# A change to a kernel

A Trainium2 kernel in raw Bass. Each change is traced through the code before it is run; then its result is given, and at the end why.

## The inputs

From the reference program:

~~~python
D_MODEL = 1024
BATCH = 1
SEQ = 256
DEPTH = 2
N_MIXERS = 2
RET_QK_DIM = 256
RET_HEADS = D_MODEL // RET_QK_DIM
RET_V_DIM = 2 * RET_QK_DIM
RET_QK = RET_HEADS * RET_QK_DIM
RET_V = RET_HEADS * RET_V_DIM
RET_CHUNK = 128
ROPE_BASE = 10000.0
DILATED_PAIRS = ((128, 1), (512, 4), (2048, 16))
ATT_GROUPS = 3
ATT_HEAD_DIM = 64
ATT_HEADS = D_MODEL // ATT_HEAD_DIM
ATT_GROUP_W = ATT_HEADS * ATT_HEAD_DIM
BAND_BLOCK = 128
NUM_BUCKETS = 32
MAX_DISTANCE = 2048
D_FF = ((8 * D_MODEL + 3 * 256 - 1) // (3 * 256)) * 256
DEEPNORM_ALPHA = (2 * DEPTH) ** 0.25
DEEPNORM_BETA = (8 * DEPTH) ** -0.25
LN_EPS = 1e-5
GN_EPS = 1e-5
D_MIX = D_MODEL
ATT_HEADS_2 = 8
ATT_HD = 64
D_ATT = ATT_HEADS_2 * ATT_HD
D_CONV = 256
CONV_GROUPS = 4
CONV_K = 31
D_RNN = 256
RNN_BLOCKS = 4
RNN_BD = D_RNN // RNN_BLOCKS
RNN_CONV_K = 4
RG_C = 8.0
Q_BLOCK = 128
EPS = 1e-6
Q0, Q1 = 0, D_ATT
K0, K1 = Q1, Q1 + D_ATT
V0, V1 = K1, K1 + D_ATT
F0, F1 = V1, V1 + ATT_HEADS_2
R0, R1 = C1, C1 + D_RNN
def setup_inputs(seed=0):
    out = dict(first_inputs(seed))
    for name, value in second_inputs(seed + 1).items():
        if name != "x":
            out[name + "_2"] = value
    return out
def setup_inputs(seed=0):
    import zlib
    import numpy as np
    out = dict(_drawn_inputs(seed))
    spreads = {}
    factors = {'rel_bias': 2.99,
     'norm1_g_2': 4.299,
     'conv_dw_b_2': 11.632,
     'conv_ln_g_2': 42.876,
     'conv_ln_b_2': 44.051,
     'rg_conv_b_2': 2.8,
     'rg_b_r_2': 24.07,
     'rg_b_i_2': 8.0,
     'norm2_g_2': 29.693,
     'final_g_2': 35.296}
    for name, (base, spread) in spreads.items():
        noise = np.random.default_rng([zlib.crc32(name.encode()), seed]).standard_normal(out[name].shape)
        drawn = base * np.exp(spread * noise) if base else spread * noise
        out[name] = __import__('jax').numpy.asarray(drawn.astype(out[name].dtype))
    for name, factor in factors.items():
        out[name] = (out[name] * factor).astype(out[name].dtype)
    return out
~~~

## The kernel

This version passes the check below. Parts that the changes do not touch are left out, as marked.

~~~python
from contextlib import ExitStack
import numpy as np
import concourse.bass as bass
from concourse import mybir
F32 = mybir.dt.float32
F32R = mybir.dt.float32r
U32 = mybir.dt.uint32
ACT = mybir.ActivationFunctionType
ALU = mybir.AluOpType
AX = mybir.AxisListType.X
P = 128
T = 256
D = 1024
DB = D // P
TILE = 1024
NC_T = T // P
# ... lines 17 to 54 left out
NCONST = 656
# ... lines 56 to 61 left out
NVEC = 276
def build(nc, stream, x_in, consts, ret_c, att_c, vecs, rg_w, keys, scratch, out):
    with ExitStack() as ctx:
        def sb(name, cols, dt=F32):
            return ctx.enter_context(nc.sbuf_tensor(name, [P, *cols], dt))
        def sem(name):
            return ctx.enter_context(nc.semaphore(name))
        arena = sb("arena", [32768])
        xr = sb("xr", [NC_T, D])
        xs = sb("xs", [DB, 2, T], F32R)
        xh, xl = xs[:, :, 0, :], xs[:, :, 1, :]
        with nc.sbuf_tensor("raw", [P, 4, TILE], F32) as raw:
            pass
        low = sb("wl", [4, DB, P], F32R)
        wl = [low[:, i, :, :] for i in range(4)]
        wh = [sb(f"wh{i}", [DB, P], F32R) for i in range(4)]
        mh, ml = sb("mh", [4, T], F32R), sb("ml", [4, T], F32R)
        cst = sb("cst", [NCONST])
        vec = sb("vec", [NVEC])
# ... lines 81 to 87 left out
        ps = ctx.enter_context(nc.psum_tensor("ps", [P, 8, 512], F32))
        ps_a, ps_t, ps_x = ps[:, 0:4, :], ps[:, 4:6, :], ps[:, 6:8, :]
        acc = ps_a.rearrange("p a (b t) -> p (a b) t", b=2)
# ... lines 91 to 100 left out
        ident, ones = cst[:, C_ID:C_ID + P], cst[:, C_ONE:C_ONE + P]
        flip, tri = cst[:, C_J:C_J + P], cst[:, C_MASK:C_MASK + P]
        iota, iota16 = cst[:, C_IOTA:C_IOTA + P], cst[:, C_I16:C_I16 + 16]
        zc, squares = ar(0, NC_T, D), ar(2048, D)
        ln_rows = ar(3072, 2, D)
        by_rstd, nst = ar(5120, NC_T, P), ar(5376, NC_T, 8)
        vec_rows = ar(6144, P)
        acc_rows = ps_a.rearrange("p (c h) n -> p c h n", c=NC_T)
        xr_halves = xr[:, :, :].rearrange("p c (h n) -> p c h n", h=2)
        zT = [ps[:, bank, at:at + T] for bank, at in
# ... lines 111 to 113 left out
        qk, vt, sg = ar(12288, 16, T), ar(16384, NC_T, RH * RV), ar(20480, RVB, T)
# ... lines 115 to 118 left out
        aq, ak, av = ar(8192, 24, T), ar(14336, 24, T), ar(20480, NC_T, G3 * D)
# ... lines 120 to 125 left out
        scores_at = [[ps[:, 3 * n:3 * n + 3, :].rearrange("p a b -> p (a b)")[:, 768 * s:768 * (s + 1)].rearrange(
# ... lines 127 to 131 left out
        ao = ar(0, DB, T)
        ast = ar(2048, 2, 8)
        q2, k2, v2 = ar(8192, 4, T), ar(9216, 4, T), ar(10240, NC_T, 512)
# ... lines 135 to 143 left out
        p2, o2 = ar(22144, 2, 384), ar(23296, DB, T)
# ... lines 145 to 147 left out
        sc = ar(28672, NC_T * H2, 2, P)
# ... lines 149 to 158 left out
        ee, ge = pick_part(0, 2, NC_T * H2, 16), pick_part(512, NC_T * H2, 16)
# ... lines 160 to 163 left out
        gd = pick_part(2176, 2, NC_T * H2)
        e1T, e2T, gT = (pickT[:, m, :] for m in range(3))
        oh = [t.rearrange("p a (b n) -> p (a b) n", b=2) for t in (mh, ml)]
        gated = [pick_part(512 * n, 4, P) for n in range(3)]
        raw_hid = [pick_part(1536 + T * n, T) for n in range(2)]
        hid = ar(0, NK, T)
        o_rows = ar(8192, NC_T, D)
# ... lines 171 to 177 stand in the diff
        n_acc0, n_half, n_row, n_mu, n_zc, n_std, n_by, n_turned, n_hi, n_lo, n_up = (
            sem(f"norm_{s}") for s in "first_chunk second_chunk_half residual mean centred std diagonal turned "
            "hi lo updated".split())
        rows_in_vec, rows_copied, rows_stored, ln_in = (
            sem(f"norm_rows_{s}") for s in "turned copied stored loaded".split())
        rope_mm, rope_done = sem("rope_mm"), sem("rope_done")
        r_s, r_sd, r_y, r_yg, r_sq, r_var, r_std, r_out = (
            sem(f"ret_{s}") for s in "scores decayed y gated squares var std out".split())
        f_mid = sem("ffn_mid")
        silu_done, q_scaled = sem("silu_of_sums_done"), sem("att_queries_scaled")
        b_vec, b_vecc, b_store = sem("bias_vec"), sem("bias_vec_copied"), sem("bias_stored")
        b_in = [sem(f"bias_in{n}") for n in range(4)]
        a_shared, a_s1 = sem("att_scores_bank_shared"), sem("att_scores1")
        a_s, a_b, a_m1, a_m, a_e, a_p, a_t, a_tc, a_o, a_oc, a_hi, a_lo = (
            sem(f"att_{s}") for s in "scores biased max1 max exp probs turned turned_copied out out_copied hi lo".split())
        z_done, cum_done = sem("forget_z"), sem("forget_cum")
        z_abs, z_ln = sem("forget_abs"), sem("forget_ln")
        cv_y, cv_mean, cv_cen, cv_sq, cv_var, cv_std, cv_n, cv_o = (
            sem(f"conv_{s}") for s in "y mean centred squares var std normed out".split())
        k_in = [sem(f"keys_in{j}") for j in range(4)]
        bd_in, xc_done, rg_mm, rg_sig, rates_in, rg_exp, rg_m2, rg_mult, rg_o = (
            sem(s) for s in "bd_in rnn_x rnn_mm rnn_sigmoid rnn_rates rnn_exp rnn_m2 rnn_mult rnn_out".split())
        sp_abs, sp_exp = sem("rate_abs"), sem("rate_exp")
        mask_in, rows_in = sem("mask_rounded"), sem("head_rows_in")
        cv_hi, cv_lo, rg_hi, rg_lo = sem("conv_hi"), sem("conv_lo"), sem("rnn_hi"), sem("rnn_lo")
        p_s, p_sc, pick_step, p_exp, p_e, p_t, p_tc = (
            sem(s) for s in "peer_scores peer_scores_copied peer_pick_step peer_exp "
            "peer_picked peer_turned peer_turned_copied".split())
        g_hot, g_gated = sem("peer_onehots"), sem("peer_gated_rows")
        g_mm, g_mul = sem("peer_gates"), sem("peer_weighted")
        g_put, g_late = sem("peer_gates_put"), sem("peer_late_weighted")
        o_ready, o_stored = sem("out_ready"), sem("out_stored")
        block = ctx.enter_context(nc.Block())
        NORMS = [("ln", "acc", V_LNG, V_LNB), ("ln", "acc", V_LNG + 8, V_LNB + 8),
                 ("ln", "acc", V_LNG + 16, V_LNB + 16), ("ln", "acc", V_LNG + 24, V_LNB + 24),
                 ("rms", None, V_N1, None), ("rms", "acc", V_N2, None),
                 ("rms", "acc", V_N1 + 8, None), ("rms", "acc", V_N2 + 8, None),
                 ("rms", "acc", V_FIN, None)]
        split_before = [8 * sum(j not in (3, 8) for j in range(k)) for k in range(10)]
        ln_before = [sum(m == "ln" for m, *_ in NORMS[:k]) for k in range(10)]
        acc_before = [sum(src == "acc" for _, src, _, _ in NORMS[:k]) for k in range(10)]
        row_before = [3 * sum(src is not None for _, src, _, _ in NORMS[:k]) for k in range(10)]
        def acc_tiles(k):
# ... lines 221 to 226 stand in the diff
                sp.dma_start(raw[:, slot, :], stream[bass.ds(g, 1), :, :].rearrange("a p n -> p (a n)")) \
                    .then_inc(raw_ready[slot], 16)
            def rows_behind(b):
                n = b - START["att"]
# ... lines 231 to 236 left out
                if h == 0 and g == 0:
                    sp.wait_ge(b_store, 16)
                    sp.wait_ge(n_up, 4)
                if h >= 4:
                    sp.wait_ge(a_b, h - 3)
                sp.dma_start(bs[h % 4][:, g, :], bass.AP(
                    scratch.tensor, (g * AH + h) * 384, [[1, P], [1, T]])).then_inc(b_in[h % 4], 16)
            def one_by_one(first, sources):
                for b, g in enumerate(sources, first):
                    sp.wait_ge(mm_done, b - 3)
                    load(b % 4, g)
                    rows_behind(b)
            def in_order(first, end):
                a, z = (first + 3) // 4, end // 4
                one_by_one(first, range(first, 4 * a))
                with sp.Fori(a, z) as i:
                    for s in range(4):
                        sp.wait_ge(mm_done, i * 4 + (s - 3))
                        load(s, i * 4 + s)
                one_by_one(4 * z, range(4 * z, end))
            def in_parts(first, parts):
# ... lines 258 to 265 stand in the diff
                    rows_behind(b)
            def value_parts(g, count):
                return [(g + j // 4 * 4, j % 4) for j in range(count)]
            def out_parts(g, order):
                return [(g + 4 * h, part) for part in order for h in range(2)]
# ... lines 271 to 277 left out
            for p in range(1, DB):
# ... lines 279 to 286 left out
                in_parts(g + 21, out_parts(g + 21, B_PARTS))
                in_order(g + 29, end)
            for n, (c, a, z) in enumerate(OUT_PIECES):
                sp.wait_ge(o_ready, n + 1)
                sp.dma_start(out[c * P:(c + 1) * P, a:z], o_rows[:, c, a:z]).then_inc(o_stored, 16)
# ... lines 292 to 298 stand in the diff
            def gains(k, first=None):
                for n in range(8):
                    if first is not None:
                        pool.wait_ge(mm_done, first + 3 * n)
                    pool.dma_start(ln_rows[:, n // 4, n % 4 * T:(n % 4 + 1) * T],
# ... lines 304 to 310 left out
            pool.dma_start(ac[0:33, :], att_c).then_inc(attc_in, 16)
# ... lines 312 to 334 left out
        def _(act):
# ... lines 336 to 341 left out
            def hi(b, i=None, body=0):
                if i is None and b >= TILES:
                    return
                n = 0 if i is None else i
                act.wait_ge(raw_ready[b % 4], 16 * (b // 4 + 1) + n * (4 * body))
                if b >= 4:
                    act.wait_ge(mm_done, (b - 3) + n * body)
                A(wh[b % 4][:, :, :], raw[:, b % 4, :].rearrange("p (a b) -> p a b", a=DB), ACT.Copy) \
                    .then_inc(w_hi, 1)
            def evacuate(g, e, dst, func=ACT.Copy, i=None, body=0, ebody=0, scale=1.0, bias=None,
# ... lines 352 to 355 left out
                if back:
                    src = src.rearrange("p (c t) -> p c t", c=NC_T)[:, :, ::-1]
                    dst = dst.rearrange("p (c t) -> p c t", c=NC_T)
                kw = {} if bias is None else {"bias": bias}
                A(dst, src, func, scale=scale, **kw).then_inc(evac, 1)
            def run(g0, e0, count, dst, **kw):
                func = kw.get("func", ACT.Copy)
                with act.Fori(0, count // 4) as i:
                    if func != ACT.Copy:
                        A(unused, ones[:, 0:1], func)
                    for j in range(4):
                        hi(g0 + j + 2, i, 4)
# ... lines 368 to 371 left out
            def values(g0, n0, count, dst):
                for m in range(count):
                    hi(g0 + m + 2)
                    if m % 4 == 3:
                        n = m // 4
                        act.wait_ge(mm_done, g0 + m + 1)
                        A(dst[:, 0, 512 * n:512 * (n + 1)], ps_a[:, 2 * ((n0 + n) % 2), :], ACT.Copy) \
                            .then_inc(v_rows[0], 1)
            def one(ap, n):
                return ap[:, bass.ds(n, 1), :].rearrange("p a b -> p (a b)")
            def pair_hi(src, u, i=None, step=0, tile=0, body=0):
# ... lines 383 to 386 left out
                A(mh[:, s:s + 2, :], src, ACT.Copy).then_inc(m_hi, 1)
            def norm(k, nxt=None, before=0, after=0):
                kind, source, gain, bias = NORMS[k]
                eps = vec[:, V_EPS1:V_EPS1 + 1] if kind == "ln" else vec[:, V_EPS2:V_EPS2 + 1]
                for n in range(before):
                    hi(nxt + n)
                A(unused, ones[:, 0:1], ACT.Sqrt)
                for c in range(NC_T):
                    if kind == "ln":
                        act.wait_ge(n_mu, 2 * ln_before[k] + c + 1)
                        link(A(squares, xr[:, c, :], ACT.Square, accum_out=nst[:, c, 2:3], bias=nst[:, c, 1:2]))
                    elif source is None:
                        act.wait_ge(n_up, 2 * ln_before[k - 1] + c + 1)
                        link(A(squares, xr[:, c, :], ACT.Square, accum_out=nst[:, c, 2:3]))
                    elif c == 0:
                        act.wait_ge(n_row, row_before[k] + 1)
                        link(A(squares, xr[:, c, :], ACT.Square, accum_out=nst[:, c, 2:3]))
# ... lines 404 to 411 left out
                    if c == 0 and k == 4:
                        hi(nxt + 1)
                for n in range(before, before + after):
                    hi(nxt + n)
                if k in (3, 8):
                    return
                for b in range(DB):
                    act.wait_ge(n_turned, split_before[k] + b + 1)
                    if kind == "ln":
# ... lines 421 to 438 stand in the diff
                    act.wait_ge(mm_done, m + 1)
                    link(A(v, ps_a[:, 2 * (h % 2), :], ACT.Copy, accum_out=nst[:, 0, 0:1]))
                    link(A(nst[:, 0, 1:2], nst[:, 0, 0:1], ACT.Copy, scale=-1.0 / RV))
                    A(v, v, ACT.Identity, bias=nst[:, 0, 1:2]).then_inc(v_rows[0], 1)
                    act.wait_ge(v_rows[0], h + 1)
            with act.Fori(0, 4) as i:
                for j in range(4):
                    hi(RET_QK + j + 2, i, 4)
            def ret_square(h):
# ... lines 448 to 450 left out
                A(rsq, acc[:, 4 * (h % 2):4 * (h % 2) + 4, :], ACT.Square).then_inc(r_sq, 1)
            def ret_std(h):
                act.wait_ge(r_var, h + 1)
                A(rstat[:, h % 2, 0, :], ps_x[:, 1, 0:T], ACT.Sqrt, bias=vec[:, V_EPS1:V_EPS1 + 1],
                  scale=1.0 / RV).then_inc(r_std, 1)
            for n in range(16):
                hi(RET_G + n + 2)
# ... lines 458 to 466 left out
            for j in range(12):
                hi(RET_O + j + 2)
# ... lines 469 to 472 left out
            for j in range(12, 14):
                hi(RET_O + j + 2)
            norm(0, START["ffn0"], 1, 1)
            def ffn(k):
                name = f"ffn{k}"
                g0, e0, u0 = START[name], EV[name], PAIR[name]
                def a_tiles(g, e, u, i=None):
                    for j in range(4):
                        hi(g + j + 2, i, 12)
# ... lines 482 to 487 left out
                for j in range(2):
                    hi(g0 + j + 2)
                for j in range(2):
                    silu_of_sum(e0 + j, j, fg[:, 0, j * T:(j + 1) * T])
                for j in range(2, 4):
                    hi(g0 + j + 2)
                pair(0, g0)
                with act.Fori(0, (FU - 1) // 2) as i:
                    A(unused, ones[:, 0:1], ACT.Silu)
                    for v in range(2):
                        b = g0 + 4 + 6 * v
                        a_tiles(b, e0 + 4 + 4 * v, v + 1, i)
                        hi(b + 4 + 2, i, 12)
                        pair(v + 1, b, i)
                        hi(b + 5 + 2, i, 12)
# ... lines 503 to 505 left out
            def att_tile(p, i):
                g, m = g0 + (24 + 6 * p if p else 0) + i, 8 * (i // 2) + p
                for b in range(g + 2, g + 3) if p or i > 1 else range(g + 2, g + 4 - 2 * i):
                    hi(b)
                if i % 2 == 0:
                    act.wait_ge(evac, e0 + 6 * p + i + 1)
                    A(aq[:, m, :].rearrange("p (c t) -> p c t", c=NC_T),
                      sums[:, i // 2 % 2, :].rearrange("p (c t) -> p c t", c=NC_T)[:, :, ::-1],
                      ACT.Copy, scale=HD ** -0.5).then_inc(q_scaled, 1)
            for i in range(6):
                att_tile(0, i)
                if i == 3:
                    act.wait_ge(b_vec, 1)
                    for g in range(G3):
                        A(bv[0:AH, g, :], ps_a[0:AH, g, 0:384], ACT.Copy).then_inc(b_vecc, 1)
            values(g0 + 6, 4, 24, av)
# ... lines 522 to 530 left out
            def turned(h):
                dst = turned_at[h % 2]
                act.wait_ge(a_t, h + 1)
                A(dst[:, 0:512], ps[:, turn_bank(h), :], ACT.Copy).then_inc(a_tc, 1)
                A(dst[:, 512:1024], ps[:, 6, :], ACT.Copy).then_inc(a_tc, 1)
                A(dst[:, 1024:1152], ps[:, 7, 0:P], ACT.Copy).then_inc(a_tc, 1)
            def outs(p):
                act.wait_ge(a_o, 2 * p + 2)
                A(ao[:, p, :].rearrange("p (c t) -> p c t", c=NC_T),
                  ps[:, 7, T:2 * T].rearrange("p (c t) -> p c t", c=NC_T)[:, :, ::-1], ACT.Copy).then_inc(a_oc, 2)
            def outs_hi(p):
                act.wait_ge(a_oc, 2 * p + 2)
                A((mh if p < 4 else xh)[:, p, :], ao[:, p, :], ACT.Copy).then_inc(a_hi, 1)
            for p in range(1, DB):
# ... lines 545 to 564 left out
            hi(g0 + 74)
            turned(13)
            hi(g0 + 75)
# ... lines 568 to 573 left out
            hi(g0 + 76)
            hi(g0 + 77)
            turned(14)
            hi(g0 + 78)
            turned(15)
            hi(g0 + 79)
# ... lines 580 to 585 left out
            for k in range(2):
                g0, e0 = START[f"b{k}"], EV[f"b{k}"]
                dsts = [(fz[0:H2, 0, :], ACT.Identity, {"bias": vec[0:H2, V_BF + k:V_BF + k + 1], "rows": H2})]
# ... lines 589 to 605 left out
                def turned2(h):
                    act.wait_ge(a_t, n0 + h + 1)
                    A(p2T[h % 2], ps_x[:, 0, 0:384], ACT.Copy).then_inc(a_tc, 1)
                def out2(j):
                    act.wait_ge(a_o, n0 + 2 * j + 2)
                    A(o2[:, j, :], ps_x[:, 1, 0:T], ACT.Copy).then_inc(a_oc, 2)
                def heads_hi(j):
                    act.wait_ge(a_oc, n0 + 2 * j + 2)
                    A((mh[:, 1 + j, :] if j < 3 else xh[:, 3, :]), o2[:, j, :], ACT.Copy).then_inc(a_hi, 1)
                for p in range(27):
# ... lines 616 to 620 left out
                    if p == 1:
                        A(ident_r, ident, ACT.Copy).then_inc(mask_in, 1)
                        A(tri_r, tri, ACT.Copy).then_inc(mask_in, 1)
# ... lines 624 to 626 left out
                    elif p == 5:
                        act.wait_ge(rg_mm, k + 1)
                        for b in range(2):
                            c = 2 * k + b
                            A(rr[:, b, :], ps_a[:, 0, b * T:(b + 1) * T], ACT.Sigmoid,
                              bias=vec[:, V_BR + c:V_BR + c + 1]).then_inc(rg_sig, 1)
                            A(ri[:, b, :], ps_a[:, 1, b * T:(b + 1) * T], ACT.Sigmoid,
                              bias=vec[:, V_BI + c:V_BI + c + 1]).then_inc(rg_sig, 1)
# ... lines 635 to 641 left out
                    elif p == 10:
                        act.wait_ge(mm_done, g0 + 11)
                        A(v2[:, 0, :], ps_a[:, 2, :], ACT.Copy).then_inc(v_rows[0], 1)
                    elif 13 <= p < 23 and p % 2:
# ... lines 646 to 653 left out
                        else:
                            act.wait_ge(rg_o, k + 1)
                            A(xh[:, 6:8, :], o2[:, 6:8, :], ACT.Copy).then_inc(rg_hi, 1)
# ... lines 657 to 669 left out
                    elif p == 25:
                        act.wait_ge(cv_n, k + 1)
                        for b in range(2):
                            c = 2 * k + b
                            A(o2[:, 4 + b, :], cy[:, b, :], ACT.Silu, scale=vec[:, V_CG + c:V_CG + c + 1],
                              bias=vec[:, V_CN + c:V_CN + c + 1]).then_inc(cv_o, 1)
                        act.wait_ge(cv_o, 2 * k + 2)
                        A(xh[:, 4:6, :], o2[:, 4:6, :], ACT.Copy).then_inc(cv_hi, 1)
# ... lines 678 to 704 left out
                for c in range(NC_T):
                    A(pickT[:, 0:3, c * P:(c + 1) * P], ps_x[:, c, 0:384].rearrange("p (a b) -> p a b", a=3),
                      ACT.Copy).then_inc(p_tc, 1)
# ... lines 708 to 730 left out
                def put_gates(n):
                    first = U_FREE + n + 1
                    act.wait_ge(g_mm, U_STEPS * k + n + 1)
                    A(hid[:, first:NK, 4 * n:4 * n + 4],
                      ps_a[:, n % 4, :].rearrange("p (t m) -> p m t", t=4)[:, first:NK, :], ACT.Copy).then_inc(g_put, 1)
# ... lines 736 to 738 left out
                for n in range(U_LATE):
                    hi(gu + U_FREE + n + 2)
# ... lines 741 to 750 left out
                with act.Fori(0, 31) as i:
                    for j in range(4):
                        hi(gv + j + 2, i, 4)
# ... lines 754 to 756 left out
                for j in range(124, 126):
                    hi(gv + j + 2)
# ... lines 759 to 763 left out
        def _(dve):
# ... lines 765 to 771 left out
            def lo(b, i=None, body=0):
                if i is None and b >= TILES:
                    return
                n = 0 if i is None else i
                dve.wait_ge(w_hi, b + 1 + n * body)
                V.tensor_tensor(wl[b % 4][:, :, :], raw[:, b % 4, :].rearrange("p (a b) -> p a b", a=DB),
                                wh[b % 4][:, :, :].bitcast(F32), ALU.subtract).then_inc(w_lo, 1)
# ... lines 779 to 781 left out
            def pair_lo(src, u, i=None, step=0):
# ... lines 783 to 785 left out
                V.tensor_tensor(ml[:, s:s + 2, :], src, mh[:, s:s + 2, :].bitcast(F32), ALU.subtract) \
                    .then_inc(m_lo, 1)
            def residual(k, c, halves):
                ln, h = NORMS[k][0] == "ln", slice(halves[0], halves[-1] + 1)
# ... lines 790 to 794 left out
            def norm(k, nxt=None, before=0, after=0, first_sum=None):
# ... lines 796 to 813 left out
                def centred(c):
# ... lines 815 to 817 left out
                    V.scalar_tensor_tensor(out=zc[:, c, :], in0=xr[:, c, :], scalar=nst[:, c, 1:2],
                                           in1=ln_rows[:, 0, :], op0=ALU.add, op1=ALU.mult).then_inc(n_zc, 1)
                def scaled(c):
                    dve.wait_ge(n_std, 2 * k + c + 1)
                    link(V.reciprocal(nst[:, c, 4:5], nst[:, c, 3:4]))
                    if split:
                        V.tensor_scalar(by_rstd[:, c, :], ident, nst[:, c, 4:5], None, ALU.mult).then_inc(n_by, 1)
                def updated(c):
                    V.scalar_tensor_tensor(out=xr[:, c, :], in0=zc[:, c, :], scalar=nst[:, c, 4:5],
                                           in1=ln_rows[:, 1, :], op0=ALU.mult, op1=ALU.add).then_inc(n_up, 1)
                def out_piece(c, a, z):
                    V.scalar_tensor_tensor(out=o_rows[:, c, a:z], in0=xr[:, c, a:z], scalar=nst[:, c, 4:5],
# ... lines 830 to 863 left out
                for b in range(DB):
                    dve.wait_ge(n_hi, split_before[k] + b + 1)
                    if ln:
                        V.scalar_tensor_tensor(out=xl[:, b, :], in0=zT[b], scalar=vec[:, bias + b:bias + b + 1],
                                               in1=xh[:, b, :].bitcast(F32), op0=ALU.add, op1=ALU.subtract) \
                            .then_inc(n_lo, 1)
                    else:
                        V.scalar_tensor_tensor(out=xl[:, b, :], in0=zT[b], scalar=vec[:, gain + b:gain + b + 1],
                                               in1=xh[:, b, :].bitcast(F32), op0=ALU.mult, op1=ALU.subtract) \
                            .then_inc(n_lo, 1)
                for n in range(before, before + after):
                    lo(nxt + n)
                if ln:
                    for n in range(3):
                        lo(nxt + 2 + n)
# ... lines 879 to 896 stand in the diff
            link(V.tensor_tensor(spw[:, 3, :], spw[:, 3, :], spw[:, 2, :], ALU.mult))
            link(V.tensor_tensor(spw[:, 4, :], spw[:, 3, :], spw[:, 3, :], ALU.mult))
            link(V.memset(spw[:, 5, :], 1.0 / 19))
            for n in range(17, 0, -2):
# ... lines 901 to 908 left out
            def values(g0, n0, count, dst):
                for m in range(count):
                    lo(g0 + m + 2)
                    if m % 4 == 3:
                        n = m // 4
                        dve.wait_ge(mm_done, g0 + m + 1)
# ... lines 915 to 921 stand in the diff
                    dve.wait_ge(mm_done, m + 1)
                    link(V.tensor_reduce(nst[:, 1, 0:1], bank, AX, ALU.add))
                    link(V.tensor_scalar(nst[:, 1, 1:2], nst[:, 1, 0:1], -1.0 / RV, None, ALU.mult))
                    V.tensor_scalar(v, bank, nst[:, 1, 1:2], None, ALU.add).then_inc(v_rows[1], 1)
                    dve.wait_ge(v_rows[1], h + 1)
            dve.wait_ge(retc_in, 16)
            cos, sin, t1, t2 = (v.rearrange("p (a t) -> p a t", a=2) for v in (
                rc[:, R_COS:R_COS + 512], rc[:, R_SIN:R_SIN + 512], rt[:, 0, :], rt[:, 1, :]))
            def rope(b):
# ... lines 931 to 933 left out
                link(V.tensor_tensor(t2, ps_x[:, b % 2, :].rearrange("p (a t) -> p a t", a=2), sin, ALU.mult))
                V.tensor_tensor(pair, t1, t2, ALU.add).then_inc(rope_done, 1)
                dve.wait_ge(rope_done, b + 1)
            def ret_decay(h):
# ... lines 938 to 940 left out
                V.tensor_tensor(sd[:, h % 2, :], ps_x[:, 0, 0:384], rc[:, R_D + 384 * h:R_D + 384 * (h + 1)],
# ... lines 942 to 945 left out
            def ret_gate(h):
                dve.wait_ge(r_y, h + 1)
                dve.wait_ge(silu_done, 4 * h + 4)
                V.tensor_tensor(ry[:, 4 * h:4 * h + 4, :], acc[:, 4 * (h % 2):4 * (h % 2) + 4, :],
# ... lines 950 to 960 left out
            for n in range(16):
# ... lines 962 to 987 left out
                elif n == 13:
                    ret_recip(3)
                    y3 = ry[:, 12:16, :]
                    V.tensor_tensor(y3, acc[:, 4:8, :], rstat[:, 1, 1, :].unsqueeze(1).to_broadcast([P, 4, T]),
# ... lines 992 to 1050 left out
            values(g0 + 6, 4, 24, av)
# ... lines 1052 to 1066 left out
            def att_max0(h):
                s, probs = h % 2, probs_at[h % 4]
                dve.wait_ge(a_s, h + 1)
                V.tensor_tensor_reduce(out=probs[:, 768:1152].rearrange("p (g j) -> p g j", g=G3),
                                       in0=ps[:, scores0_bank[h >= AH - 2][s], 0:384].rearrange(
# ... lines 1072 to 1079 left out
            def outs_lo(p):
                dve.wait_ge(a_hi, p + 1)
                high, low = (mh, ml) if p < 4 else (xh, xl)
                V.tensor_tensor(low[:, p, :], ao[:, p, :], high[:, p, :].bitcast(F32), ALU.subtract).then_inc(a_lo, 1)
# ... lines 1084 to 1118 left out
            for k in range(2):
# ... lines 1120 to 1168 left out
                def heads_lo(j):
                    dve.wait_ge(a_hi, DB + 4 * k + j + 1)
                    high, low = (mh[:, 1 + j, :], ml[:, 1 + j, :]) if j < 3 else (xh[:, 3, :], xl[:, 3, :])
                    V.tensor_tensor(low, o2[:, j, :], high.bitcast(F32), ALU.subtract).then_inc(a_lo, 1)
                def mixed_lo(hi_done, lo_done, first):
                    dve.wait_ge(hi_done, k + 1)
                    b = slice(first, first + 2)
                    V.tensor_tensor(xl[:, b, :], o2[:, b, :], xh[:, b, :].bitcast(F32), ALU.subtract).then_inc(lo_done, 1)
# ... lines 1177 to 1195 left out
                V.tensor_tensor(decay_r[32:32 + H2, :], z[5], decay_r[0:H2, :].bitcast(F32), ALU.subtract)                     .then_inc(cum_done, 1)
# ... lines 1197 to 1428 left out
        def _(pe):
# ... lines 1430 to 1440 left out
            def turn(k, c, b):
                src = zc if NORMS[k][0] == "ln" else xr
# ... lines 1443 to 1446 left out
            def tile_a(b, e, i=None, body=0, ebody=0, norm=None):
                wait_tile(b, i, body)
                wait_free(e, i, ebody)
                for c in range(DB):
                    if norm is not None:
                        pe.wait_ge(n_lo, split_before[norm] + c + 1)
                    ins = passes(ps_t[:, e % 2, 0:T], (wh[b % 4][:, c, :], wl[b % 4][:, c, :]),
                                 (xh[:, c, :], xl[:, c, :]), c == 0, c == DB - 1)
# ... lines 1455 to 1457 left out
            def tile_sums(b, e, i=None, body=0, ebody=0, norm=None):
                wait_tile(b, i, body)
                wait_free(e, i, ebody)
                for c in range(DB):
# ... lines 1462 to 1464 left out
                    ins = M(ps_t[:, e % 2, 0:T], wl[b % 4][:, c, :], xh[:, c, :], start=False, stop=(c == DB - 1),
# ... lines 1466 to 1469 left out
            def tile_b(b, u, j, first=False, last=False, i=None, body=0, ustep=0):
# ... lines 1471 to 1473 left out
                for c in range(NC_T):
                    t = slice(c * P, (c + 1) * P)
# ... lines 1476 to 1481 left out
            def last_tiles(b, slots):
                def block(n, c, h):
                    u, j = slots[n]
                    t = slice(c * P, (c + 1) * P)
# ... lines 1486 to 1503 left out
            def out_part(b, first, h, part, mixed, wait_part, kbs=(0, 1)):
                wait_tile(b, None, 0)
                wait_part(part)
                for kb in kbs:
                    high, low = mixed(2 * part + kb)
                    for c in range(NC_T):
                        t = slice(c * P, (c + 1) * P)
                        ins = passes(ps_a[:, 2 * c + h, :], (high[:, t], low[:, t]),
                                     (wh[b % 4][:, kb:DB:2, :], wl[b % 4][:, kb:DB:2, :]),
# ... lines 1513 to 1515 left out
            def last_parts(b, part, mixed, wait_part):
                def block(c, h):
                    t, w = slice(c * P, (c + 1) * P), (b + h) % 4
                    for kb in range(2):
                        high, low = mixed(2 * part + kb)
                        ins = passes(ps_a[:, 2 * c + h, :], (high[:, t], low[:, t]),
                                     (wh[w][:, kb:DB:2, :], wl[w][:, kb:DB:2, :]), False, kb == 1, skip=True)
# ... lines 1523 to 1527 left out
                block(0, 1).then_inc(n_acc0, 1)
                block(1, 0).then_inc(n_half, 1)
                block(1, 1).then_inc(mm_done, 2)
            def run(tile, g0, e0, count):
# ... lines 1532 to 1543 stand in the diff
                    for kb in range(2):
                        for c in range(NC_T):
                            d, t = 2 * (m % 4) + kb, slice(c * P, (c + 1) * P)
                            ins = passes(ps_a[:, 2 * (n % 2) + c, :], (xh[:, d, t], xl[:, d, t]),
# ... lines 1548 to 1553 stand in the diff
            def norm(k):
                kind, source = NORMS[k][0], NORMS[k][1]
                for c in range(NC_T):
                    pe.wait_ge(n_by, split_before[k] // 4 + c + 1)
                    if kind == "ln":
                        pe.wait_ge(n_zc, 2 * ln_before[k] + c + 1)
                    for b in (0, 1, 4, 5, 6, 7, 2, 3) if c == 0 else range(6):
# ... lines 1561 to 1575 stand in the diff
                pe.wait_ge(evac, 2 * b + 2)
                if b >= 2:
                    pe.wait_ge(rope_done, b - 1)
                for j in range(2):
                    ins = M(ps_x[:, b % 2, j * T:(j + 1) * T], rc[:, R_ROT:R_ROT + P], qk[:, 2 * b + j, :],
                            start=True, stop=True)
                ins.then_inc(rope_mm, 1)
            def ret_scores(h):
# ... lines 1584 to 1587 left out
                for j in range(2):
                    dst = ps_x[:, 0, 0:T] if j == 0 else ps_x[:, 0, T:T + P]
# ... lines 1590 to 1593 left out
            def ret_values(h):
# ... lines 1595 to 1600 left out
                for b in range(4):
                    c0 = h * RV + b * P
                    dst = acc[:, 4 * (h % 2) + b, :]
# ... lines 1604 to 1606 left out
            def ret_var(h):
# ... lines 1608 to 1610 left out
                for b in range(4):
                    ins = M(ps_x[:, 1, 0:T], ones, rsq[:, b, :], start=(b == 0), stop=(b == 3))
# ... lines 1613 to 1668 left out
            for i in range(6):
                tile_sums(g0 + i, e0 + i, norm=1 if i == 0 else None)
                if i == 2:
                    pe.wait_ge(attc_in, 16)
# ... lines 1673 to 1677 left out
            values(g0 + 6, 4, 24)
            def att_scores1(p):
# ... lines 1680 to 1685 left out
                for n in range(3):
                    for s in range(2):
# ... lines 1688 to 1691 left out
                        ins = M(scores_at[p == DB - 1][s][:, g, :], aq[r:r + HD, m, P:T], ak[r:r + HD, m, :],
# ... lines 1693 to 1697 left out
            def att_scores0(p):
                pe.wait_ge(a_m1, 2 * p + 2)
                for g in range(G3):
                    for s in range(2):
                        r, m = 64 * s, 8 * g + p
                        ins = M(ps[:, scores0_bank[p == DB - 1][s], g * P:(g + 1) * P], aq[r:r + HD, m, 0:P],
# ... lines 1704 to 1706 left out
            def att_turn(h):
# ... lines 1708 to 1711 left out
                for g in range(2):
                    dst = ps[:, turn_bank(h), g * T:(g + 1) * T]
                    nc.tensor.transpose(dst[:, 0:P], probs[:, 768 + g * P:768 + (g + 1) * P], ident)
                    nc.tensor.transpose(dst[:, P:T], probs[:, g * T:g * T + P], ident)
                if h:
                    pe.wait_ge(a_tc, 3 * h - 1)
                nc.tensor.transpose(ps[:, 6, 0:P], probs[:, 1024:1152], ident)
                nc.tensor.transpose(ps[:, 6, P:T], probs[:, 2 * T:2 * T + P], ident)
                for g in range(2):
                    nc.tensor.transpose(ps[:, 6, T + g * P:T + (g + 1) * P], probs[:, g * T + P:(g + 1) * T], ident)
# ... lines 1722 to 1724 left out
                nc.tensor.transpose(ps[:, 7, 0:P], probs[:, 2 * T + P:3 * T], ident).then_inc(a_t, 1)
# ... lines 1726 to 1780 left out
            for k in range(2):
# ... lines 1782 to 1812 left out
                def att2_turn(h):
# ... lines 1814 to 1819 left out
                    nc.tensor.transpose(ps_x[:, 0, T:T + P], p2[:, s, P:T], ident).then_inc(a_t, 1)
# ... lines 1821 to 1850 left out
                def b_part(part):
                    if part < 2:
                        pe.wait_ge(a_lo, DB + 4 * k + 2 * part + 2)
# ... lines 1854 to 2056 left out
~~~

## The check

Each version is built for the chip and then run in the instruction-level simulator with its race detector on. The run must end, and the outputs must be finite and agree with the reference within bounds. A version can fail by a data race, a semaphore race, a deadlock, NaN or inf, wrong values, a read of memory that it has not written, or a refusal by the build. The simulator fills memory that was never written with NaN and refuses most reads of bytes that still belong to an earlier tile.

## Change 1, to the kernel above

~~~diff
--- before.py
+++ after.py
@@ -171,7 +171,8 @@
         raw_ready = [sem(f"raw_ready{i}") for i in range(4)]
         w_hi, w_lo, mm_done, evac = sem("w_hi"), sem("w_lo"), sem("mm_done"), sem("evac")
         m_hi, m_lo = sem("m_hi"), sem("m_lo")
-        const_in, vec_in, x_in_s, retc_in, attc_in = sem("const_in"), sem("vectors_in"), sem("x_in"), sem("retc_in"), sem("attc_in")
+        const_in, vec_in, ident_in, retc_in, attc_in = sem("const_in"), sem("vectors_in"), sem("identity_in"), sem("retc_in"), sem("attc_in")
+        x_in_s = [sem(f"x_in{g}") for g in range(4)]
         x_turned, x_hi, x_lo = sem("x_turned"), sem("x_hi"), sem("x_lo")
         v_rows = [sem(f"value_rows{c}") for c in range(NC_T)]
         dve_step, act_step = sem("dve_step"), sem("act_step")
@@ -221,6 +222,9 @@
             return [START["ffn0"], START["att"], START["ffn1"], START["b0"], 0,
                     START["b0"] + 29, START["b1"], START["b1"] + 29, TILES][k]
         OUT_PIECES = [(0, 0, D), (1, 0, D // 2), (1, D // 2, D)]
+        def x_piece(eng, g):
+            eng.dma_start(xr[:, :, T * g:T * (g + 1)], x_in.rearrange("(c p) d -> p c d", p=P)[:, :, T * g:T * (g + 1)]) \
+                .then_inc(x_in_s[g], 16)
         @block.sync
         def _(sp):
             def load(slot, g):
@@ -258,8 +262,8 @@
                 for b, (g, part) in enumerate(parts, first):
                     if b >= 4:
                         sp.wait_ge(mm_done, b - 3)
-                    elif b == 2:
-                        sp.wait_ge(x_in_s, 16)
+                    elif b in (1, 2):
+                        sp.wait_ge(x_in_s[b - 1], 16)
                     sp.dma_start(raw[:, b % 4, :].rearrange("p (m n) -> p m n", m=4),
                                  stream[bass.ds(g, 4), :, 2 * P * part:2 * P * (part + 1)].rearrange("m p n -> p m n")) \
                         .then_inc(raw_ready[b % 4], 16)
@@ -292,7 +296,8 @@
             sp.wait_ge(o_stored, 16 * len(OUT_PIECES))
         @block.gpsimd
         def _(pool):
-            pool.dma_start(xr[:, :, :], x_in.rearrange("(c p) d -> p c d", p=P)).then_inc(x_in_s, 16)
+            x_piece(pool, 2)
+            x_piece(pool, 3)
             pool.dma_start(vec[:, :], vecs).then_inc(vec_in, 16)
             pool.wait_ge(x_turned, 4)
             pool.dma_start(rc, ret_c).then_inc(retc_in, 16)
@@ -421,18 +426,24 @@
                         A(xh[:, b, :], zT[b], ACT.Identity, bias=vec[:, bias + b:bias + b + 1]).then_inc(n_hi, 1)
                     else:
                         A(xh[:, b, :], zT[b], ACT.Copy, scale=vec[:, gain + b:gain + b + 1]).then_inc(n_hi, 1)
-            act.dma_start(cst[:, :], consts).then_inc(const_in, 16)
-            hi(0)
-            hi(1)
+            act.dma_start(cst[:, 0:P], consts[:, 0:P]).then_inc(ident_in, 16)
+            x_piece(act, 0)
+            x_piece(act, 1)
+            act.dma_start(cst[:, P:], consts[:, P:]).then_inc(const_in, 16)
             for g in range(4):
+                hi(g)
                 act.wait_ge(x_turned, g + 1)
-                A(xh[:, 2 * g:2 * g + 2, :], acc[:, 2 * g:2 * g + 2, :], ACT.Copy).then_inc(x_hi, 1)
+                A(xh[:, 2 * g:2 * g + 2, :], ps[:, 4 + g, :].rearrange("p (b t) -> p b t", b=2), ACT.Copy) \
+                    .then_inc(x_hi, 1)
+            hi(4)
+            hi(5)
             act.wait_ge(rows_in_vec, 1)
             A(vec_rows[0:104, :], ps_x[0:104, 0, 0:P], ACT.Copy).then_inc(rows_copied, 1)
             act.wait_ge(sp_abs, 1)
             A(spw[:, 2, :], spw[:, 1, :], ACT.Exp, scale=-1.0).then_inc(sp_exp, 1)
             for m in range(16):
-                hi(m + 2)
+                if m >= 4:
+                    hi(m + 2)
                 if m % 4 == 3:
                     h = m // 4
                     v = vt[:, 0, RV * h:RV * (h + 1)]
@@ -879,18 +890,21 @@
                         first_sum(n)
                         if n:
                             updated(n - 1)
-            lo(0)
-            lo(1)
+            for g in range(4):
+                lo(g)
+                dve.wait_ge(x_hi, g + 1)
+                b = slice(2 * g, 2 * g + 2)
+                V.tensor_tensor(xl[:, b, :], ps[:, 4 + g, :].rearrange("p (b t) -> p b t", b=2),
+                                xh[:, b, :].bitcast(F32), ALU.subtract).then_inc(x_lo, 1)
+            lo(4)
+            lo(5)
+            dve.wait_ge(ident_in, 16)
             dve.wait_ge(const_in, 16)
             dve.wait_ge(vec_in, 16)
             V.tensor_tensor(head_rows[:, :], ident[:, 0:H2], ident[:, 32:32 + H2], ALU.add).then_inc(rows_in, 1)
             lam = vec[:, V_LAM:V_LAM + 4]
             link(V.tensor_scalar(spw[:, 0, :], lam, -1.0, None, ALU.mult))
             V.tensor_tensor(spw[:, 1, :], spw[:, 0, :], lam, ALU.max).then_inc(sp_abs, 1)
-            for g in range(4):
-                dve.wait_ge(x_hi, g + 1)
-                b = slice(2 * g, 2 * g + 2)
-                V.tensor_tensor(xl[:, b, :], acc[:, b, :], xh[:, b, :].bitcast(F32), ALU.subtract).then_inc(x_lo, 1)
             dve.wait_ge(sp_exp, 1)
             link(V.tensor_scalar(spw[:, 3, :], spw[:, 2, :], 2.0, None, ALU.add))
             link(V.reciprocal(spw[:, 3, :], spw[:, 3, :]))
@@ -915,7 +929,8 @@
                         V.tensor_copy(dst[:, 1, 512 * n:512 * (n + 1)], ps_a[:, 2 * ((n0 + n) % 2) + 1, :]) \
                             .then_inc(v_rows[1], 1)
             for m in range(16):
-                lo(m + 2)
+                if m >= 4:
+                    lo(m + 2)
                 if m % 4 == 3:
                     h = m // 4
                     v, bank = vt[:, 1, RV * h:RV * (h + 1)], ps_a[:, 2 * (h % 2) + 1, :]
@@ -1532,12 +1547,24 @@
                 with pe.Fori(0, count // 4) as i:
                     for j in range(4):
                         tile(g0 + j, e0 + j, i, 4, 4)
+            def turn_x(g):
+                pe.wait_ge(x_in_s[g], 16)
+                for j in range(2):
+                    for c in range(NC_T):
+                        b = 2 * g + j
+                        ins = nc.tensor.transpose(ps[:, 4 + g, j * T + c * P:j * T + (c + 1) * P],
+                                                  xr[:, c, b * P:(b + 1) * P], ident)
+                ins.then_inc(x_turned, 1)
             def values(g0, n0, count):
                 for m in range(count):
                     b, n = g0 + m, n0 + m // 4
+                    if b == 0:
+                        turn_x(0)
+                    if b < 3:
+                        turn_x(b + 1)
                     wait_tile(b, None, 0)
                     if b < 4:
-                        pe.wait_ge(x_lo, max(b + 1, 2))
+                        pe.wait_ge(x_lo, b + 1)
                     if m % 4 == 0 and m >= 8:
                         for c in range(NC_T):
                             pe.wait_ge(v_rows[c], n - 1)
@@ -1548,6 +1575,10 @@
                                          (wh[b % 4][:, kb:DB:2, :], wl[b % 4][:, kb:DB:2, :]),
                                          d == 0, d == DB - 1, skip=True)
                     ins.then_inc(mm_done, 1)
+                    if b == 4:
+                        pe.wait_ge(const_in, 16)
+                        pe.wait_ge(vec_in, 16)
+                        nc.tensor.transpose(ps_x[0:104, 0, 0:P], vec[:, 0:104], ident).then_inc(rows_in_vec, 1)
             def all_values(n):
                 for c in range(NC_T):
                     pe.wait_ge(v_rows[c], n)
@@ -1561,15 +1592,7 @@
                         if (c, b) == (0, 2) and source is not None:
                             pe.wait_ge(n_row, row_before[k] + 3)
                         turn(k, c, b)
-            pe.wait_ge(const_in, 16)
-            pe.wait_ge(x_in_s, 16)
-            for b in range(DB):
-                for c in range(NC_T):
-                    ins = nc.tensor.transpose(acc[:, b, c * P:(c + 1) * P], xr[:, c, b * P:(b + 1) * P], ident)
-                if b % 2:
-                    ins.then_inc(x_turned, 1)
-            pe.wait_ge(vec_in, 16)
-            nc.tensor.transpose(ps_x[0:104, 0, 0:P], vec[:, 0:104], ident).then_inc(rows_in_vec, 1)
+            pe.wait_ge(ident_in, 16)
             values(0, 0, 16)
             pe.wait_ge(retc_in, 16)
             def rope(b):
~~~

### Trace

1. Inventory, in diff order.
- Semaphores: `x_in_s` becomes four, `ident_in` is new.
- `x_piece(eng, g)`: DMA of `xr[:, :, 256g:256g+256]`, increments `x_in_s[g]` by 16.
- SP `in_parts`: b=1 waits for `x_in_s[0]`, b=2 for `x_in_s[1]`.
- Pool: pieces 2 and 3 replace the whole x load.
- ACT: `cst` loads in two parts with pieces 0 and 1 between; `hi(0..3)` interleave with x high parts read from banks 4 to 7; `hi(4)`, `hi(5)` follow; the loop skips `hi` for m<4.
- DVE: the same for `lo` and `x_lo`; `ident_in` wait added; the old `x_lo` loop removed.
- PE: `turn_x` into banks 4 to 7, called from `values`; the x_lo wait becomes b+1; the vec transpose moves behind b==4; the old prologue is removed.

2. Semaphore budget. The printed lists came to about 119 before; four more give about 123, below the 256 on the core, of which some are reserved. Each `x_in_s[g]` receives one DMA's 16 and is never reused. SP and PE may both wait for 16 on the first two. No other increment can meet those waits.

3. Bytes of xr. Pieces cover columns 0-255, 256-511, 512-767 and 768-1023, so all 1024. `turn_x(g)` reads columns `b*P` for b=2g and 2g+1, that is 256g to 256g+255, after `pe.wait_ge(x_in_s[g], 16)`. For g=3 that is 768 to 1023. The columns match. The full 16 means the data landed, by the DMA page of the Trainium skill, and separate semaphores avoid the shared-count hazard. Later readers of xr follow `mm_done` values that PE reaches only after all four waits.

4. Is the identity complete at PE's first transpose? PE begins with `pe.wait_ge(ident_in, 16)`, which covers `cst[:, 0:P]`. The value of C_ID is in left-out lines. NCONST=656 equals five 128-wide tables plus 16, so an identity at column 0 is consistent but not proved. The second DMA writes columns 128 to 655, disjoint from the first.

5. Who reads the rest of `cst`, now that x_turned no longer implies const_in? DVE waits for both semaphores before `head_rows`. PE waits for const_in at b==4, before any use of `ones` or `tri`. ACT first uses `ones` in later code, after `act.wait_ge(rows_in_vec, 1)`, and that increment follows PE's const_in wait. Pool's printed work is DMA with no source in `cst`; lines 312 to 334 are left out.

6. PSUM layout. `turn_x(g)` writes `ps[:, 4+g, j*T + c*P ...]`: j=0,c=0 at 0; j=0,c=1 at 128; j=1,c=0 at 256; j=1,c=1 at 384. ACT and DVE view the bank as `(b t)` with b=2, t=256; ACT stores in `xh[:, 2g:2g+2, :]` and DVE in `xl[:, 2g:2g+2, :]`. Block 2g+j and token c*128+i agree. Shapes are [P,2,256] on all sides. DVE takes one PSUM input and one SBUF input, which is legal.

7. Bank sharing. Bank 4: PE writes, `x_turned` 1, ACT reads, `x_hi` 1, DVE reads after `x_hi` 1. No two engines overlap in it. While ACT reads bank 4, PE may write bank 5; while DVE reads 4, ACT may read 5. Those are different banks, which the PSUM page of the Trainium skill says do not collide. Matmuls for n=0 write banks 0 and 1, no longer holding x. Bank 7 (g=3) follows the same chain.

8. Bank 6 is reused by the vec transpose. Could ACT or DVE still be reading piece 2 there? At b=3 PE has waited for `x_lo` 4; DVE completes x_lo 3 before 4, and x_lo 3 follows x_hi 3. The transpose comes after b=4's matmuls. Safe. The later writes to banks 4 and 5 by `tile_a`/`tile_sums` also follow x_lo 4. ACT's copy of the rows precedes its `sp_exp`, DVE waits for `sp_exp` before it raises `evac`, and rope's first write of bank 6 waits for `evac` 2.

9. First trips on PE. m=0: turn_x(0), turn_x(1), tile 0, x_lo 1, reads d=0,1. m=1: turn_x(2), x_lo 2, d=2,3. m=2: turn_x(3), x_lo 3, d=4,5. m=3: x_lo 4, d=6,7. The weaker wait, b+1 instead of max(b+1,2), covers exactly the blocks read. xh is ordered through DVE's x_hi wait. The group in banks 0 and 1 starts at d==0; interleaved transposes land in other banks, so they do not clear its bits.

10. Does the interleaving hang? ACT needs `raw_ready[0]` and x_turned 1; PE gives x_turned 1 with no tile wait before it, and x_turned 2 also. x_turned 3 needs PE m=0 done: it needs w_lo 1 and x_lo 1, obtained from `hi(0)`, `lo(0)` and piece 0. x_turned 4 needs m=1, hence `hi(1)`, `lo(1)`, x_lo 2, all earlier in ACT's and DVE's order than the g=3 wait. ACT does `hi(2)` before waiting for x_turned 3, which needs only raw slot 2. SP holds slots 1 and 2 for pieces 0 and 1, issued by ACT before any wait.

11. Tail of the prologue. `hi(4)` waits for mm_done 1 and `hi(5)` for 2; SP's loads 4 and 5 wait for the same values. DVE does `lo(4)` and `lo(5)` after w_hi 5 and 6, before its constant waits. PE m=4 therefore has its tile, then signals rows_in_vec. ACT copies the rows, waits for sp_abs (DVE gives it needing only ACT work that stands before this wait), and signals sp_exp, which frees DVE. The cycle that might arise, rows_in_vec needing tile 4 while ACT waits, is closed by the placement of `hi(4)` and `lo(4)` before those waits.

12. Main loop. For m<4 no hi; m=3 waits for mm_done 4, reached with tiles 0 to 3. m=4 gives `hi(6)` (mm_done 3), a middle trip m=7 gives `hi(9)`, m=15 gives `hi(17)`. The next loop starts at RET_QK+2=18. No tile is skipped or repeated. DVE matches. PE's m=8 waits for v_rows 1, given at m=3 by both engines.

13. Other calls of `values`: the attention call uses g0+6, far above 4, so neither `turn_x` nor the b==4 branch repeats. b==4 comes once and needs vec_in from Pool's third DMA, which Pool issues before `pool.wait_ge(x_turned, 4)`. Pool is then released by PE at m=2. The body of `wait_tile` is left out; its calls keep the earlier form.

14. Weighing. No fault was found. The riskiest new access is the vec transpose into bank 6 over x piece 2, closed by `pe.wait_ge(x_lo, b + 1)` at b=3. What remains open is the unseen C_ID and hidden Pool lines. The forecast is that the version passes.

Verdict before the run: it passes the check (chance of passing: 88 in 100).

### Result

The version passed the check. It also gave the right result on a Trainium2 chip.

## Why change 1 passed

A near version deadlocked:

~~~text
DeadlockException: Deadlock detected!
simulate(): machine quiescent with 54 timeline(s) still parked — deadlock:
  core 0 I-10183: parked on SemWait { wait: SyncWait { sync_type: semaphore, id: 105, ant_name: Some("w_lo"), wait_mode: sem_ge_imm, wait_value: Some(5), wait_reg: None }, receive_overhead_ns: 29 }
  core 0 I-10201: pa
~~~

From that version to this one:

~~~diff
--- before.py
+++ after.py
@@ -436,4 +436,6 @@
                 A(xh[:, 2 * g:2 * g + 2, :], ps[:, 4 + g, :].rearrange("p (b t) -> p b t", b=2), ACT.Copy) \
                     .then_inc(x_hi, 1)
+            hi(4)
+            hi(5)
             act.wait_ge(rows_in_vec, 1)
             A(vec_rows[0:104, :], ps_x[0:104, 0, 0:P], ACT.Copy).then_inc(rows_copied, 1)
@@ -441,5 +443,5 @@
             A(spw[:, 2, :], spw[:, 1, :], ACT.Exp, scale=-1.0).then_inc(sp_exp, 1)
             for m in range(16):
-                if m >= 2:
+                if m >= 4:
                     hi(m + 2)
                 if m % 4 == 3:
@@ -895,4 +897,6 @@
                 V.tensor_tensor(xl[:, b, :], ps[:, 4 + g, :].rearrange("p (b t) -> p b t", b=2),
                                 xh[:, b, :].bitcast(F32), ALU.subtract).then_inc(x_lo, 1)
+            lo(4)
+            lo(5)
             dve.wait_ge(ident_in, 16)
             dve.wait_ge(const_in, 16)
@@ -926,5 +930,5 @@
                             .then_inc(v_rows[1], 1)
             for m in range(16):
-                if m >= 2:
+                if m >= 4:
                     lo(m + 2)
                 if m % 4 == 3:
@@ -1555,6 +1559,8 @@
                 for m in range(count):
                     b, n = g0 + m, n0 + m // 4
-                    if b < 4:
-                        turn_x(b)
+                    if b == 0:
+                        turn_x(0)
+                    if b < 3:
+                        turn_x(b + 1)
                     wait_tile(b, None, 0)
                     if b < 4:
@@ -1570,4 +1576,8 @@
                                          d == 0, d == DB - 1, skip=True)
                     ins.then_inc(mm_done, 1)
+                    if b == 4:
+                        pe.wait_ge(const_in, 16)
+                        pe.wait_ge(vec_in, 16)
+                        nc.tensor.transpose(ps_x[0:104, 0, 0:P], vec[:, 0:104], ident).then_inc(rows_in_vec, 1)
             def all_values(n):
                 for c in range(NC_T):
@@ -1585,7 +1595,4 @@
             pe.wait_ge(ident_in, 16)
             values(0, 0, 16)
-            pe.wait_ge(const_in, 16)
-            pe.wait_ge(vec_in, 16)
-            nc.tensor.transpose(ps_x[0:104, 0, 0:P], vec[:, 0:104], ident).then_inc(rows_in_vec, 1)
             pe.wait_ge(retc_in, 16)
             def rope(b):
~~~

The place most easily broken is the loop of engines around the vector transpose. On ACT, `act.wait_ge(rows_in_vec, 1)` stands before `sp_exp` and the m loop. On DVE, `dve.wait_ge(sp_exp, 1)` stands before its m loop. PE raises `rows_in_vec`.

In the near version PE raised it only after `values(0, 0, 16)`, while `hi(4)` and `lo(4)` came at m=2 of the loops behind those waits. Tile 4 needs `w_lo` at 5. `lo(4)` stood behind `sp_exp`, `sp_exp` behind `rows_in_vec`, and `rows_in_vec` behind tile 4. The message shows I-10183 parked on `w_lo` with value 5. That this is PE at tile 4 is likely, since the message does not name the engine.

Two moves break the cycle here. `hi(4)`, `hi(5)`, `lo(4)` and `lo(5)` now stand before the waits. From PE they need only `mm_done` 1 and 2, as do the loads behind them. The transpose stands under `if b == 4:`, so PE raises `rows_in_vec` before it asks for tile 6, whose `hi(6)` is in the m loop. The loops start at `m >= 4`, so no tile is split twice.

The deciding rule comes from the code: each engine's stream passes its waits in order, so a wait must not precede what its own release needs. The version also gave the right result on the chip.

The trace in hindsight. The forecast was right. Step 11 decided it: it names the cycle, "rows_in_vec needing tile 4 while ACT waits", and closes it by the placement of `hi(4)` and `lo(4)`, which the near version lacked, together with the transpose at b==4, without which PE would still need tile 6 first. Step 10 covers the earlier tiles correctly. Step 4 rested on the unseen C_ID, step 5 on hidden Pool lines, step 12 on an unseen RET_QK start, and step 13 on the hidden body of `wait_tile`. The pass gives no sign of trouble from any of these; the right result on the chip agrees.

To carry over. When a transpose that signals another engine moves behind or into a tile loop on PE, list every tile PE must finish before the signal, and check that ACT and DVE prepare those tiles before they wait, directly or through each other, on it.
